# A change to a kernel

A Trainium2 kernel in raw Bass. Each change is traced through the code before it is run; then its result is given, and at the end why.

## The inputs

From the reference program:

~~~python
D_MODEL = 2048
BATCH = 1
SEQ = 256
DEPTH = 1
N_META = 16
CONV_W = D_MODEL // 2
N_CONV_GROUPS = 16
CONV_K = 3
RWKV_W = D_MODEL // 2
HEAD_N = 64
N_RWKV_HEADS = RWKV_W // HEAD_N
DECAY_LORA = 96
AAA_LORA = 96
GATE_LORA = 256
D_FF = 5632
FFN_K = 3
RMS_EPS = 1e-6
GN_EPS = 64e-5
DECAY_SCALE = math.exp(-0.5)
CONV_COLS = 3 * CONV_W
RWKV_COLS = 3 * RWKV_W + DECAY_LORA + AAA_LORA + GATE_LORA
IN_COLS = CONV_COLS + RWKV_COLS
N_MIXERS = 4
HEAD_DIM = 64
N_HEADS = D_MODEL // HEAD_DIM
N_KV_HEADS = N_HEADS // 4
GQA_GROUP = N_HEADS // N_KV_HEADS
WINDOW = 128
Q_BLOCK = 128
DIFF_HEADS = D_MODEL // (2 * HEAD_DIM)
DIFF_V_DIM = 2 * HEAD_DIM
HGRN_HEAD_DIM = 128
HGRN_HEADS = D_MODEL // HGRN_HEAD_DIM
HGRN_CHUNK = 64
IDX_HEADS = 16
IDX_DIM = 64
TOPK_MAX = 256
CONV_WIDTH = 3
NUM_BUCKETS = 32
MAX_DISTANCE = 128
N_SWA = len(range(0, DEPTH, N_MIXERS))
N_DIFF = len(range(1, DEPTH, N_MIXERS))
N_HGRN = len(range(2, DEPTH, N_MIXERS))
SWA_IN = sum(SWA_SPLITS)
def setup_inputs(seed=0):
    out = dict(first_inputs(seed))
    for name, value in second_inputs(seed + 1).items():
        if name != "x":
            out[name + "_2"] = value
    return out
def setup_inputs(seed=0):
    import zlib
    import numpy as np
    out = dict(_drawn_inputs(seed))
    spreads = {}
    factors = {'w_decay_up': 8.0, 'k_k': 7.489, 'ln_x_b': 3.223, 'swa_sinks_2': 5.346}
    for name, (base, spread) in spreads.items():
        noise = np.random.default_rng([zlib.crc32(name.encode()), seed]).standard_normal(out[name].shape)
        drawn = base * np.exp(spread * noise) if base else spread * noise
        out[name] = __import__('jax').numpy.asarray(drawn.astype(out[name].dtype))
    for name, factor in factors.items():
        out[name] = (out[name] * factor).astype(out[name].dtype)
    return out
~~~

## The kernel

This version passes the check below. Parts that the changes do not touch are left out, as marked.

~~~python
import math
from contextlib import ExitStack
import numpy as np
import concourse.bass as bass
from concourse import mybir
F32 = mybir.dt.float32
F32R = mybir.dt.float32r
ALU = mybir.AluOpType
ACT = mybir.ActivationFunctionType
P = 128
D = 2048
KT = D // P
SEQ = 256
N_META = 16
L = SEQ + N_META
D_FF = 5632
FT = D_FF // P
RW = D // 2
RT = RW // P
HEAD = 64
LORA = 96
N_HEADS = 32
QB = 128
DECAY_SCALE = math.exp(-0.5)
RMS_EPS = 1e-6
# ... lines 26 to 29 left out
TU = L - SEQ
PROJECTIONS = [("w_in", 13, 8), ("w_out", 4, 8), ("gate_up", 22, 8), ("down", 4, 22),
               ("in2", 6, 8), ("out2", 4, 8), ("up2", 22, 8), ("down2", 4, 22)]
FIRST, GROUPS, CHUNKS = {}, {}, {}
_n = 0
for _name, _g, _c in PROJECTIONS:
    FIRST[_name], GROUPS[_name], CHUNKS[_name] = _n, _g, _c
    _n += _g * _c
N_CHUNKS = _n
RING = 4
TWO = [(g, c) for c in range(6) for g in range(2)] + [(0, 6), (0, 7), (1, 6), (1, 7)]
# ... lines 41 to 47 stand in the diff
    _n += _w
N_VEC = _n
C = 64
CHUNK_LENGTHS = [64, 64, 64, 64, 16]
LEVELS = [6, 6, 6, 6, 4]
SLOTS_OF = [["gram", "turn"] + [part + str(l) for l in range(1, LEVELS[c]) for part in "PJ"] + ["update", "output"]
# ... lines 54 to 65 left out
FIRST_FILL = 7 * 8
# ... lines 67 to 80 left out
WEAVE_FIRST = FIRST["in2"] + 24
# ... lines 82 to 94 left out
    def add(self):
        self.n = self.n + 1
        return self.n
# ... lines 98 to 102 left out
def program(nc, d):
    with ExitStack() as ctx:
        def sem(name):
            return ctx.enter_context(nc.semaphore(name))
        base = [0]
        def at(name, shape, dt, offset):
            with ExitStack() as s:
                if offset:
                    s.enter_context(nc.sbuf_tensor(name + "_below", [P, offset // 4], F32))
                return s.enter_context(nc.sbuf_tensor(name, shape, dt))
        def persistent(name, shape, dt=F32):
            t = at(name, shape, dt, base[0])
            size = 4 * int(np.prod(shape[1:]))
            base[0] += -(-size // 32) * 32
            return t
        raw = persistent("raw", [P, RING, 2, 512])
        wh = persistent("wh", [P, RING, 2, 512], F32R)
        wl = persistent("wl", [P, RING, 2, 512], F32R)
        vec = persistent("vec", [P, N_VEC])
        ident = persistent("ident", [P, P])
        ones = persistent("ones", [P, P])
        bones = persistent("bones", [P, P])
        rstd = persistent("rstd", [P, L])
        rstd_post = persistent("rstd_post", [P, L])
        LENT = base[0] - 4 * L
        sq = persistent("sq", [P, 2, L])
        sq_sum = persistent("sq_sum", [P, L])
        sq_last = persistent("sq_last", [P, 4, L])
# ... lines 131 to 136 stand in the diff
            return at(name, shape, dt, R + offset)
        h = region("h", [P, KT, L], 0)
        xh = region("xh", [P, KT, L], 17408, F32R)
        xl = region("xl", [P, KT, L], 34816, F32R)
        x2 = region("x2", [P, KT, 2, SEQ], 17408, F32R)
# ... lines 142 to 163 left out
        table = region("table", [32, N_HEADS], 82816)
# ... lines 165 to 192 left out
        mix = region("mix", [P, KT, LG], 116000)
        gt = region("gt", [P, 4, LG], 52224)
        cv = region("cv", [P, 4, SEQ], 56352)
        sg = region("sg", [P, 4, SEQ], 60448)
        ut = region("ut", [P, 4, SEQ], 64544)
        av = region("av", [P, 4, SEQ], 68640)
# ... lines 199 to 204 stand in the diff
        vt = region("vt", [P, 2, 512], 76800)
        bias = region("bias", [P, N_HEADS, SEQ], 80896)
        yy = region("yy", [P, KT, 2, SEQ], 113664, F32R)
        y2h, y2l = yy[:, :, 0], yy[:, :, 1]
# ... lines 209 to 218 left out
        sinks, nsinks, negmax, rowsum, rdenom = small
        mix2 = region("mix2", [P, KT, SEQ], 52224)
        ps = ctx.enter_context(nc.psum_tensor("ps", [P, 8, 512], F32))
        landed = [sem(f"landed{i}") for i in range(RING)]
        high_ready, low_ready, chunk_used = sem("high_ready"), sem("low_ready"), sem("chunk_used")
# ... lines 224 to 230 left out
        x_high, x_low, h_ready = sem("x_high"), sem("x_low"), sem("h_ready")
        sq_ready, sq_added = sem("sq_ready"), sem("sq_added")
        last_sq, gained, eps_ready = sem("last_sq"), sem("gained"), sem("eps_ready")
# ... lines 234 to 236 left out
        group_read = sem("group_read")
        cv_ready, sg_ready, av_ready, act_high, act_low = (sem("cv_ready"), sem("sg_ready"), sem("av_ready"),
                                                           sem("act_high"), sem("act_low"))
        dve_step, z_edge_zero = sem("dve_step"), sem("z_edge_zero")
# ... lines 241 to 246 stand in the diff
                                                                    sem("out_half"), sem("state_half"), sem("old_out"))
        front_read, gate_done, gate_read = sem("front_read"), sem("gate_done"), sem("gate_read")
        gram_done, k_masked, b_masked = sem("gram_done"), sem("k_masked"), sem("b_masked")
        k_turned, am_turned, vb_turned, b_turned = (sem("k_turned"), sem("am_turned"), sem("vb_turned"),
# ... lines 251 to 270 left out
        G0, n = {}, 0
        for name, groups, _ in PROJECTIONS:
            G0[name] = n
            n += groups
        scratch = nc.dram_tensor("bias_rows", [N_HEADS, 384], F32, kind="Internal").ap()
        def vcol(name, i):
            return vec[:, bass.ds(VEC[name] + i, 1)]
# ... lines 278 to 289 stand in the diff
            n = TOKENS[name]
            if name in OUTPUTS:
                return [(0, 0, 0, n)]
            first = min(n, 512 - n)
            return [(0, n, 0, first)] + ([(1, n, first, n - first)] if first < n else [])
        def x_halves(name):
            return (x2[:, :, 0], x2[:, :, 1]) if name == "up2" else (xh, xl)
        def token_parts(name):
            parts = -(-TOKENS[name] // P)
            m = TOKENS[name] // parts
            return [(b, m * b, m) for b in range(parts)]
# ... lines 301 to 306 stand in the diff
        Z_BANK = [7] * LAST + [5]
        TA = T0[LAST - 1]
        TILE_HALF = [slice(0, 4), slice(4, 8)]
        def level(c, l):
            return sum(LEVELS[:c]) + l + 1
# ... lines 312 to 328 left out
        def _(sp):
            def tiles_in(j):
                sp.dma_start(h[:, 2 * j:2 * j + 2, :], d["ht"][:, 2 * j:2 * j + 2, :]).then_inc(h_landed[j], 16)
# ... lines 332 to 336 left out
            for name, groups, chunks in PROJECTIONS:
                weights = d[name]
                first = FIRST[name]
                if first == 0:
                    for j in range(RING):
                        if j == 1:
                            sp.wait_ge(h_landed[0], 16)
                        if j >= 2:
                            sp.wait_ge(landed[j - 2], 16)
                        if j == 0:
                            sp.dma_start(raw[:, 0, 0], weights[0, :, 0]).then_inc(half_landed, 16)
                            sp.dma_start(raw[:, 0, 1], weights[0, :, 1]).then_inc(landed[0], 16)
                            continue
                        sp.dma_start(raw[:, j], weights[j]).then_inc(landed[j], 16)
                        tiles_in(j)
                    later = constants
                    for n in range(RING, 4 * RING):
                        sp.wait_ge(low_ready, n - RING + 1)
                        sp.dma_start(raw[:, n % RING], weights[n]).then_inc(landed[n % RING], 16)
# ... lines 356 to 358 left out
                        for dst, src, sem_of in later[0:2]:
                            sp.dma_start(dst[:], d[src]).then_inc(sem_of, 16)
                        later = later[2:]
                        if n == 3 * RING - 1:
                            sp.dma_start(vec[:, KT:N_VEC], d["vec"][:, KT:N_VEC]).then_inc(vec_rest, 16)
                start = 4 if first == 0 else 0
                with sp.Fori(start, groups * chunks // RING) as i:
# ... lines 366 to 375 stand in the diff
            pool.wait_ge(z_edge_zero, 1)
            pool.memset(gn_eps[:], GN_EPS).then_inc(eps_ready, 1)
            pool.wait_ge(eps_ready, 1)
            pool.memset(eps[:], RMS_EPS).then_inc(eps_ready, 1)
            pool.memset(sq_last[:, 0, 0:P], 1.0).then_inc(spare_ready, 1)
            pool.wait_ge(eps_ready, 2)
            for s, (name, n) in enumerate(SUMS):
                q0 = SQ0[name]
                def add(k, slot):
                    pool.wait_ge(sq_ready, q0 + k + 1)
                    pool.wait_ge(sq_added, q0 + k)
                    pool.tensor_tensor(sq_sum[:, 0:n], sq_sum[:, 0:n], sq[:, slot, 0:n], ALU.add).then_inc(sq_added, 1)
# ... lines 388 to 395 left out
                if name == "in2":
                    pool.wait_ge(sinks_landed, 16)
                    pool.tensor_scalar(nsinks[:], sinks[:], -1.0, None, ALU.mult).then_inc(nsinks_ready, 1)
                    pool.wait_ge(nsinks_ready, 1)
                    for i in range(N_PAIRS):
# ... lines 401 to 403 left out
                        pool.tensor_copy(sc[:, i % 2, :, QB:2 * QB + 130:QB + 129],
                                         nsinks[:, first:first + 5:4].unsqueeze(2).broadcast_to([P, 2, 2])).then_inc(sink_ready, 1)
# ... lines 406 to 423 left out
        def _(act):
            def high(n, slot):
                if not isinstance(n, int):
                    act.wait_ge(landed[slot], (n - slot) * (16 // RING) + 16)
                    act.wait_ge(chunk_used, n - (RING - 1))
                else:
                    act.wait_ge(landed[slot], 16 * (n // RING + 1))
                    if n >= RING:
                        act.wait_ge(chunk_used, n - RING + 1)
                act.activation(wh[:, slot], raw[:, slot], ACT.Copy).then_inc(high_ready, 1)
            def highs(first, count, slot=0):
                if isinstance(first, int):
                    count = clamp(first, count)
                for c in range(count):
                    high(first + c, (slot + c) % RING)
            def clamp(first, count):
                return max(0, min(count, N_CHUNKS - first))
            def square(src, index, n):
                if index >= 2:
                    act.wait_ge(sq_added, index - 1)
                act.activation(sq[:, index % 2, 0:n], src, ACT.Square).then_inc(sq_ready, 1)
            def take_root(name):
                act.wait_ge(ss_done, SUM[name] + 1)
                if name in OUTPUTS:
                    n = TOKENS[name]
                    b, _, m = token_parts(name)[-1]
                    act.activation(root_column[0:m, 0:b + 1], ps[0:m, 0:b + 1, 0], ACT.Sqrt, scale=1.0 / D,
                                   bias=eps[0:m, 0:1]).then_inc(root_ready, 1)
                    highs(kept(name), 1, kept(name) % RING)
                    act.wait_ge(row_again, OUTPUTS.index(name) + 1)
                    act.activation(rstd_post[:, 0:n], ps[:, 2, 0:n], ACT.Copy).then_inc(rstd_ready, 1)
                    return
                for b, col, t, n in sum_parts(name):
                    last = act.activation(root[:, t:t + n], ps[:, b, col:col + n], ACT.Sqrt, scale=1.0 / D, bias=eps[:, 0:1])
                last.then_inc(root_ready, 1)
            def x_tile(name, k, t0, gain):
                n = TOKENS[name]
                act.activation(x_halves(name)[0][:, k, 0:n], h[:, k, t0:t0 + n], ACT.Copy, scale=vcol(gain, k)).then_inc(x_high, 1)
                if FIRST[name]:
                    square(h[:, k, t0:t0 + n], SQ0[name] + k, n)
            def opening(name, tile):
                first = FIRST[name]
                for c in range(8):
                    tile(2 * c)
                    if c == 0 and first == 0:
                        act.wait_ge(half_landed, 16)
                        act.activation(wh[:, 0, 0], raw[:, 0, 0], ACT.Copy).then_inc(half_high, 1)
# ... lines 471 to 475 left out
                    if c == 0:
                        act.wait_ge(landed[0], 16)
                        act.activation(wh[:, 0, 1], raw[:, 0, 1], ACT.Copy).then_inc(high_ready, 1)
# ... lines 479 to 494 left out
            def mix_group(name, g, src, n):
                if g == 3:
                    x = OUTPUTS.index(name)
                    for k in range(4):
                        if k < 3:
                            act.wait_ge(tile_done, 3 * x + k + 1)
                        else:
                            act.wait_ge(chunk_used, FIRST[name] + 4 * CHUNKS[name])
                        if k < 2:
                            square(ps[:, 4 + k, 0:n], SQ0[name] + KT - 4 + k, n)
                        else:
                            act.activation(sq_last[:, k - 2, 0:n], ps[:, 4 + k, 0:n], ACT.Square).then_inc(last_sq, 1)
                    return
                if name in WIDE:
                    b = 4 * (g % 2)
                    act.wait_ge(chunk_used, FIRST[name] + (g + 1) * CHUNKS[name])
                    act.activation(second[:], ps[:, b:b + 4, SEQ:2 * SEQ], ACT.Copy).then_inc(second_ready, 1)
                act.wait_ge(group_read, G0[name] + g + 1)
                for k in range(4 * g, 4 * g + 4):
                    square(src[:, k, :], SQ0[name] + k, n)
                act.wait_ge(sq_ready, SQ0[name] + 4 * g + 4)
                for k in range(4 * g, 4 * g + 4):
                    act.activation(src[:, k, :], src[:, k, :], ACT.Copy, scale=vcol(POST_GAIN[name], k)).then_inc(gained, 1)
            def kept(name):
                return min(FIRST[name] + 4 * CHUNKS[name] + RING - 1, N_CHUNKS)
            def plain(name, evacuate, skipped=0, stops={}, ahead=0, late=0):
                first, per = FIRST[name], CHUNKS[name]
                for g in range(skipped, GROUPS[name]):
                    start = first + g * per + RING
                    count = clamp(start, per)
                    if g == 0:
                        start, count = start + ahead, count + late - ahead
                    if g == 1:
                        start, count = start + late, count - late
                    if name in OUTPUTS and g == GROUPS[name] - 1:
                        count = min(count, per - 1)
                        act.activation(warmed[:, 2 + OUTPUTS.index(name):3 + OUTPUTS.index(name)], eps[:], ACT.Sqrt)
                    head = min(count, 1)
                    highs(start, head, start % RING)
                    if g and g - 1 not in stops:
                        evacuate(g - 1)
                    if count - head > 8:
                        more(start + head, count - head)
                    else:
                        highs(start + head, count - head, (start + head) % RING)
                    if g in stops:
                        evacuate(g)
                        stops[g]()
                evacuate(GROUPS[name] - 1)
            def more(first, count):
                slot = first % RING
# ... lines 546 to 618 left out
            def spread_of_y(c):
                n = CHUNK_LENGTHS[c]
                act.wait_ge(spread_done, c + 1)
                act.activation(ysq[c][:, :, 0:n], bank(7)[:, :, 0:n], ACT.Sqrt, scale=1.0 / HEAD,
                               bias=gn_eps[:, 0:1]).then_inc(yroot_ready, 1)
# ... lines 624 to 631 left out
            for c in range(N_RC):
# ... lines 633 to 661 left out
                act.activation(ub[:], bank(5), ACT.Copy).then_inc(u_ready, 1)
                refill(SLOT[c, "update"])
                act.wait_ge(y_done, c + 1)
                act.activation(by_half(kn[:, :, t0:t0 + n]), halves(6)[:, :, :, 0:n], ACT.Copy).then_inc(y_ready, 1)
# ... lines 666 to 670 left out
            act.activation(yrh[:, :, 0:TA - TG], yg[:, :, 0:TA - TG], ACT.Copy).then_inc(y_high, 1)
# ... lines 672 to 676 left out
            act.activation(yrh[:, :, TA - TG:LG], yg[:, :, TA - TG:LG], ACT.Copy).then_inc(y_high, 1)
            act.dma_start(h[:], d["ht"]).then_inc(h_again, 16)
            plain("w_out", lambda g: mix_group("w_out", g, mix, LG), ahead=4, late=4)
            take_root("w_out")
            def residual_tile(name, k, t0, gain, base):
                act.wait_ge(h_ready, base + k + 1)
                x_tile(name, k, t0, gain)
            def feed_forward(name, block2):
# ... lines 685 to 691 left out
                def activated(p):
                    act.wait_ge(av_ready, p + P0 + 1)
                    act.activation(acth[:, bass.ds(p * 4, 4), :], av[:], ACT.Copy).then_inc(act_high, 1)
                def low_halves(p, half):
                    act.wait_ge(chunk_used, p * 16 + (first + 8 + 8 * half))
                    act.wait_ge(group_read, p * 2 + (G0[name] + half - 1))
                    act.wait_ge(rstd_ready, SUM[name] + 1)
                    act.activation(ups[half][:], ps[:, 4 * half:4 * half + 4, SEQ:2 * SEQ], ACT.Copy).then_inc(ups_ready, 1)
# ... lines 700 to 726 left out
            act.dma_start(sinks[:], d["sinks"]).then_inc(sinks_landed, 16)
# ... lines 728 to 730 left out
            act.dma_start(bias[:], bias_src).then_inc(bias_landed, 16)
            highs(FIRST["in2"] + 19, 6, 3)
            act.wait_ge(v_turned, 1)
            act.activation(vt[:], ps[:, 6:8, :], ACT.Copy).then_inc(vt_ready, 1)
            highs(FIRST["in2"] + 25, 3, 1)
            def softmax_pair(i):
# ... lines 737 to 742 left out
                for e in range(2):
                    for b, cols in enumerate((slice(0, QB + 1), slice(QB + 1, SINKW))):
                        last = act.activation(pr[:, s, e, cols], sc[:, s, e, cols], ACT.Exp, scale=-1.0,
                                              bias=negmax[:, s, e, b:b + 1], accum_out=rowsum[:, s, e, b:b + 1])
# ... lines 747 to 749 left out
            def turn_out(i):
# ... lines 751 to 753 left out
                act.activation(pt[:, i % 2].rearrange("p t q -> p (t q)"),
                               ps[:, 6:8, :].rearrange("p b n -> p (b n)")[:, 0:6 * QB], ACT.Copy).then_inc(pt_ready, 1)
            def out_high(i):
                act.wait_ge(o_done, i + 1)
                act.activation(y2h[:, i], ps[:, 7, SEQ:2 * SEQ], ACT.Copy).then_inc(o_high, 1)
# ... lines 759 to 768 left out
                for n in WEAVE_USED[i][0]:
                    high(n + RING, n % RING)
            for n in WEAVE_USED[-1][1]:
                high(n + RING, n % RING)
            plain("out2", lambda g: mix_group("out2", g, mix2, SEQ), ahead=WOVEN_OUT)
# ... lines 774 to 781 stand in the diff
            def half_split(kk):
                dve.tensor_tensor(wl[:, 0, kk], raw[:, 0, kk], wh[:, 0, kk].bitcast(F32), ALU.subtract).then_inc((half_low, low_ready)[kk], 1)
            def low(n, slot):
                dve.wait_ge(high_ready, n + 1)
                dve.tensor_tensor(wl[:, slot], raw[:, slot], wh[:, slot].bitcast(F32), ALU.subtract).then_inc(low_ready, 1)
            def lows(first, count, slot=0):
                for c in range(count):
# ... lines 789 to 791 left out
            def more(first, count):
                slot = first % RING
# ... lines 794 to 796 left out
            def inverse_root(name, dst):
                s, n = SUM[name], TOKENS[name]
                dve.wait_ge(root_ready, s + 1)
                dve.reciprocal(dst[:, 0:n], root[:, 0:n]).then_inc(rstd_ready, 1)
                dve.wait_ge(rstd_ready, s + 1)
            def inverse_column_of(name):
                dve.wait_ge(root_ready, SUM[name] + 1)
                b, _, m = token_parts(name)[-1]
                dve.reciprocal(inverse_column[0:m, 0:b + 1], root_column[0:m, 0:b + 1]).then_inc(column_ready, 1)
                dve.wait_ge(row_done, OUTPUTS.index(name) + 1)
# ... lines 807 to 833 left out
            def plain(name, evacuate, skipped=0, stops={}, middles={}, ahead=0, late=0):
                first, per = FIRST[name], CHUNKS[name]
                for g in range(skipped, GROUPS[name]):
                    start = first + g * per + RING
                    count = clamp(start, per)
                    if g == 0:
                        start, count = start + ahead, count + late - ahead
                    if g == 1:
                        start, count = start + late, count - late
                    if name in OUTPUTS and g == GROUPS[name] - 1:
                        count = min(count, per - 1)
                    head = min(count, 1)
                    lows(start, head, start % RING)
                    if g and g - 1 not in stops:
                        evacuate(g - 1)
                    if count - head > 8:
                        more(start + head, count - head)
                    elif g in middles:
                        lows(start + head, 3, (start + head) % RING)
                        middles[g]()
                        lows(start + head + 3, count - head - 3, (start + head + 3) % RING)
                    else:
                        lows(start + head, count - head, (start + head) % RING)
                    if g in stops:
                        evacuate(g)
                        stops[g]()
                evacuate(GROUPS[name] - 1)
            def group_full(name, g):
                ahead = {("w_out", 0): 4, ("in2", 0): 6}.get((name, g), 0)
                dve.wait_ge(chunk_used, FIRST[name] + (g + 1) * CHUNKS[name] + ahead)
# ... lines 864 to 886 left out
            def z_shift(g):
# ... lines 888 to 890 left out
                dve.tensor_tensor(zd[:], z[:, 4 * g:4 * g + 4, 0:L], z[:, 4 * g:4 * g + 4, 1:L + 1],
                                  ALU.subtract).then_inc(dve_step, 1)
                dve.wait_ge(dve_step, steps.add())
                for k in range(4 * g, 4 * g + 4):
                    last = dve.scalar_tensor_tensor(z[:, k, 1:L + 1], zd[:, k % 4], vcol("mu", k), z[:, k, 1:L + 1],
                                                    ALU.mult, ALU.add)
# ... lines 897 to 919 left out
            def inverse_lengths(c, half):
                n, t0 = CHUNK_LENGTHS[c], T0[c]
                part = rkr[:, TILE_HALF[half], t0:t0 + n]
# ... lines 923 to 993 left out
            def conv_read(s):
# ... lines 995 to 997 left out
                half, part = divmod(g - 7, 3)
# ... lines 999 to 1016 left out
            def conv_rest(s):
                for age in range(4):
# ... lines 1019 to 1021 left out
                    half, part = divmod(g - 7, 3)
# ... lines 1023 to 1073 left out
            def inverse_spread(c, half):
                part = ysq[c][:, TILE_HALF[half], 0:CHUNK_LENGTHS[c]]
# ... lines 1076 to 1203 left out
            def mix_out(name, dst, n):
                def evacuate(g):
                    if g == 3:
                        for k in range(4):
                            if k < 2:
                                dve.wait_ge(sq_ready, SQ0[name] + KT - 4 + k + 1)
                            else:
                                dve.wait_ge(last_sq, 2 * OUTPUTS.index(name) + k - 1)
                            last = dve.tensor_scalar(dst[:, 4 * g + k, :], ps[:, 4 + k, 0:n], vcol(POST_GAIN[name], 4 * g + k),
                                                     None, ALU.mult)
                        last.then_inc(group_read, 1)
                        return
                    group_full(name, g)
                    if name in WIDE:
                        dve.wait_ge(second_ready, 3 * WIDE.index(name) + g + 1)
                        dve.tensor_tensor(dst[:, 4 * g:4 * g + 4, :], banks(g, 0, n), second[:], ALU.add).then_inc(group_read, 1)
                        return
                    dve.tensor_copy(dst[:, 4 * g:4 * g + 4, :], banks(g, 0, n)).then_inc(group_read, 1)
                return evacuate
# ... lines 1223 to 1226 left out
            def residual(src, n, t0, k, count, row=None):
                tiles, row = src[:, k:k + count, 0:n], over(rstd_post[:, 0:n] if row is None else row, count)
                dve.tensor_tensor(tiles, tiles, row, ALU.mult).then_inc(dve_step, 1)
                dve.wait_ge(dve_step, steps.add())
                dst = h[:, k:k + count, t0:t0 + n]
                dve.tensor_tensor(dst, dst, tiles, ALU.add).then_inc(h_ready, count)
# ... lines 1233 to 1267 left out
            def feed_forward(name, block2):
# ... lines 1269 to 1296 left out
                def upped(p):
# ... lines 1298 to 1300 left out
                    if block2:
                        if isinstance(p, int) and p == 0:
                            dve.tensor_tensor(gt[:, :, 2:2 + SEQ], ps[:, 4:8, 0:SEQ], over(rstd[:, 0:SEQ], 4),
                                              ALU.mult).then_inc(group_read, 1)
                            dve.wait_ge(group_read, p * 2 + (G0[name] + 2))
# ... lines 1306 to 1308 left out
                        dve.wait_ge(dve_step, steps.n)
                    else:
                        dve.tensor_tensor(ut[:], ps[:, 4:8, 0:SEQ], over(rstd[:, 2:2 + SEQ], 4), ALU.mult).then_inc(group_read, 1)
                        dve.wait_ge(group_read, p * 2 + (G0[name] + 2))
# ... lines 1313 to 1316 left out
                def split(p):
                    dve.wait_ge(av_ready, p + P0 + 1)
                    dve.wait_ge(act_high, p + P0 + 1)
                    dve.tensor_tensor(actl[:, bass.ds(p * 4, 4), :], av[:], acth[:, bass.ds(p * 4, 4), :].bitcast(F32),
                                      ALU.subtract).then_inc(act_low, 1)
# ... lines 1322 to 1344 left out
            dve.wait_ge(group_read, G0["in2"])
# ... lines 1346 to 1377 left out
            def normalise(i):
# ... lines 1379 to 1382 left out
                dve.reciprocal(rdenom[:, s], rowsum[:, s]).then_inc(sum_ready, 1)
# ... lines 1384 to 1391 left out
            for i in range(N_PAIRS + 2):
# ... lines 1393 to 1396 left out
                if i < N_PAIRS:
# ... lines 1398 to 1400 left out
                    if i % 4 == 0:
                        dve.wait_ge(group_read, G0["in2"] + 3 + i // 4)
# ... lines 1403 to 1413 left out
                low(n + RING, n % RING)
            plain("out2", mix_out("out2", mix2, SEQ), ahead=WOVEN_OUT)
            inverse_column_of("out2")
            dve.wait_ge(group_read, G0["up2"])
# ... lines 1418 to 1429 stand in the diff
                per = CHUNKS[name]
                chunks_of(name, g * per + FIRST[name], (FIRST[name] + parity * per) % RING, parity, moving, n,
                          range(per), before)
            def last_group(name, moving, n):
                per = CHUNKS[name]
                n0 = FIRST[name] + 3 * per
                pe.wait_ge(group_read, G0[name] + 2)
                for c in range(per):
                    pe.wait_ge(low_ready, n0 + c + 1)
                    slot = (n0 + c) % RING
                    order = [(kk, m) for kk in range(2) for m in range(4)]
                    if c == per - 1:
                        order = [(kk, m) for m in range(4) for kk in range(2)]
# ... lines 1443 to 1452 left out
                    last.then_inc(chunk_used, 1)
            def chunks_of(name, n0, slot0, parity, moving, n, rows, before=None, whole=True):
                per = CHUNKS[name]
                for c in rows:
                    if whole:
                        pe.wait_ge(low_ready, n0 + (c - rows[0] + 1))
                    slot = (slot0 + c - rows[0]) % RING
# ... lines 1460 to 1475 left out
                    last.then_inc(chunk_used, 1)
            def spare(b, count):
                for _ in range(count):
                    pe.matmul(ps[:, b, 3 * P:4 * P], ones[:], ones[:], start=True, stop=True)
            def square_sum(name):
                output = name in OUTPUTS
                if output:
                    pe.wait_ge(group_read, G0[name] + 3)
# ... lines 1484 to 1497 left out
                if output:
                    spare(3, 3)
                    pe.wait_ge(column_ready, OUTPUTS.index(name) + 1)
                    for row_bank, done in ((3, row_done), (2, row_again)):
                        for b, t, m in token_parts(name):
# ... lines 1503 to 1510 stand in the diff
                    group(name, parity, parity, moving, n, None if parity else before)
                pe.wait_ge(group_read, G0[name] + 1)
                group(name, 2, 0, moving, n)
                last_group(name, halves, n)
                square_sum(name)
            def open_two(name, moving, n):
                for x, (g, c) in enumerate(TWO):
# ... lines 1518 to 1530 left out
            def tile_and_half(k):
                pe.wait_ge(x_low, k + 1)
                if k == 1:
                    pe.wait_ge(low_ready, 1)
# ... lines 1535 to 1598 left out
            def fill(s):
                for x in FILL[s]:
                    n, kk = FIRST_FILL + x // 2, x % 2
# ... lines 1602 to 1612 left out
                    if kk == 0:
                        pe.wait_ge(low_ready, n + 1)
# ... lines 1615 to 1902 left out
            def down(name, p0):
                whole(name, lambda k: (act2[:, k], None), lambda k: (act2[:, k, 0], act2[:, k, 1]), SEQ,
                      lambda k: pe.wait_ge(act_low, p0 + k // 4 + 1))
# ... lines 1906 to 1911 left out
            pe.wait_ge(group_read, G0["in2"] + 1)
            in2_piece(2, 0, 8)
            pe.wait_ge(group_read, G0["in2"] + 2)
# ... lines 1915 to 1918 left out
            def fill_attention(part):
                for x in part:
                    n, kk = WEAVE_FIRST + x // 2, x % 2
                    if kk == 0:
                        pe.wait_ge(low_ready, n + 1)
                    if x < 48:
                        g, k = 3 + x // 16, x % 16
                        if k == 0:
                            pe.wait_ge(group_read, G0["in2"] + g)
                        hi, lo = xh[:, k, 0:SEQ], xl[:, k, 0:SEQ]
                    else:
                        k = x - 48
                        if k == 0:
                            pe.wait_ge(group_read, G0["out2"])
# ... lines 1933 to 1942 left out
                    if kk:
                        last.then_inc(chunk_used, 1)
            def scores(i):
# ... lines 1946 to 1948 left out
                if i % 4 == 1:
                    pe.wait_ge(group_read, G0["in2"] + 3 + g2)
# ... lines 1951 to 1991 left out
            n0 = FIRST["out2"] + WOVEN_OUT
            chunks_of("out2", n0, n0 % RING, 0, lambda k: (yy[:, k], None), SEQ, range(WOVEN_OUT, 8),
                      lambda k: pe.wait_ge(o_low, k + 1))
            pe.wait_ge(o_low, N_PAIRS)
            group("out2", 1, 1, lambda k: (yy[:, k], None), SEQ)
            pe.wait_ge(group_read, G0["out2"] + 1)
            group("out2", 2, 0, lambda k: (yy[:, k], None), SEQ)
# ... lines 1999 to 2005 stand in the diff
    rows, cols = w.shape
    w = w.reshape(rows // 256, 2, P, cols // 512, 512)
    return np.ascontiguousarray(w.transpose(3, 0, 2, 1, 4)).reshape(-1, P, 2, 512)
def _pad(w, axis, n):
    widths = [(0, 0)] * w.ndim
    widths[axis] = (0, n)
    return np.pad(w, widths)
# ... lines 2013 to 2015 left out
def _constants():
# ... lines 2017 to 2028 left out
    dist = np.arange(384) - (QB - 1)
    ok = (dist >= 0) & (dist < QB)
    near = np.maximum(dist, 0)
    far = np.log(np.maximum(near, 1).astype(np.float32) / np.float32(16)) / np.float32(math.log(8.0))
    bucket = np.where(near < 16, near, np.minimum(16 + (far * 16).astype(np.int32), 31))
    onehot = (np.arange(32)[:, None] == bucket[None, :]) & ok[None, :]
# ... lines 2035 to 2041 stand in the diff
    a = {k: np.asarray(v) for k, v in inputs.items()}
    hidden = np.concatenate([a["meta_tokens"], a["x"][0]], axis=0)
    conv, rwkv = a["w_in"][:, :3 * RW], a["w_in"][:, 3 * RW:]
    gate_b, gate_c, hx = np.split(conv, 3, axis=1)
    order = np.r_[RW:2 * RW, 0:RW, 2 * RW:3 * RW]
    columns = _lora_parts(rwkv[:, 3 * RW:], 1) + [rwkv[:, order]]
    for half in range(2):
        cut = slice(512 * half, 512 * half + 512)
        columns += [gate_c[:, cut], hx[:, cut], gate_b[:, cut]]
    gate, up = np.split(a["w_gate_up"], 2, axis=1)
    gate_up = np.stack([gate.reshape(D, -1, 512), up.reshape(D, -1, 512)], axis=2).reshape(D, -1)
    up2 = a["ffn_w_up_2"][0].reshape(D, 2, -1, 512).transpose(0, 2, 1, 3).reshape(D, -1)
    heads = a["swa_w_in_2"][0][:, :D].reshape(D, 4, 2, 4, HEAD).transpose(0, 1, 3, 2, 4).reshape(D, D)
# ... lines 2055 to 2061 stand in the diff
        return np.concatenate([w[[8 * g + c for g, c in TWO]], w[16:]])
    w_out = _chunks(a["w_out"])
    w_out = w_out[np.r_[0:4, 8:12, 4:8, 12:32]]
    arrays = {
        "ht": hidden.T.reshape(KT, P, L).transpose(1, 0, 2),
        "w_in": _chunks(np.concatenate(columns, axis=1)), "w_out": w_out, "gate_up": opened(_chunks(gate_up)),
        "down": _chunks(a["w_down"]), "in2": opened(_chunks(in2)), "out2": _chunks(out2), "up2": opened(_chunks(up2)),
# ... lines 2069 to 2075 stand in the diff
    named, d = {}, {}
    for name, v in arrays.items():
        v = np.ascontiguousarray(v)
        named[f"in_{name}"] = v
        d[name] = nc.dram_tensor(f"in_{name}", v.shape, mybir.dt.from_np(v.dtype), kind="ExternalInput").ap()
# ... lines 2081 to 2084 stand in the diff
~~~

## The check

Each version is built for the chip and then run in the instruction-level simulator with its race detector on. The run must end, and the outputs must be finite and agree with the reference within bounds. A version can fail by a data race, a semaphore race, a deadlock, NaN or inf, wrong values, a read of memory that it has not written, or a refusal by the build. The simulator fills memory that was never written with NaN and refuses most reads of bytes that still belong to an earlier tile.

## Change 1, to the kernel above

~~~diff
--- before.py
+++ after.py
@@ -41,7 +41,7 @@
 VEC = {}
 _n = 0
 for _name, _w in [("g_pre_mix", KT), ("g_post_mix", KT), ("g_pre_ffn", KT), ("g_post_ffn", KT),
-                  ("norm0", KT), ("norm1", KT), ("norm2", KT), ("norm3", KT), ("mu", 28), ("w0", RT),
+                  ("norm0", KT), ("norm1", KT), ("norm2", KT), ("mu", 28), ("w0", RT),
                   ("a0", RT), ("k_k", RT), ("k_a", RT), ("r_k", RT), ("ln_w", RT), ("ln_b", RT),
                   ("conv_w", 3 * RT), ("conv_ffn", 3 * FT), ("conv_ffn2", 6 * FT)]:
     VEC[_name] = _n
@@ -131,6 +131,9 @@
         root = at("root", [P, L], F32, base[0] - 4 * L)
         eps = persistent("eps", [P, 1])
         gn_eps = persistent("gn_eps", [P, 8])
+        squares = persistent("squares", [P, 2, 4])
+        partial = persistent("partial", [P, 2])
+        spread = persistent("spread", [P, 2])
         warmed = gn_eps
         R = base[0]
         def region(name, shape, offset, dt=F32):
@@ -199,6 +202,10 @@
         act2 = region("act2", [P, FT, 2, SEQ], 73216, F32R)
         acth, actl = act2[:, :, 0], act2[:, :, 1]
         mixf = region("mixf", [P, KT, SEQ], 52224)
+        ht = region("ht", [P, 2, D], 17408)
+        gain = region("gain", [P, D], 33792)
+        ft = region("ft", [P, 2, D], 52224)
+        spent = at("spent", [P, 512], F32, LENT)
         qf = region("qf", [P, KT, SEQ], 52224)
         kf = region("kf", [P, 4, SEQ], 68608)
         vf = region("vf", [P, 4, SEQ], 72704)
@@ -241,6 +248,10 @@
         yv_ready, y_high, y_low = sem("yv_ready"), sem("y_high"), sem("y_low")
         z_ready = sem("z_ready")
         stored, second_ready = sem("stored"), sem("second_ready")
+        h_turned, ht_ready, gain_landed, half_done = sem("h_turned"), sem("ht_ready"), sem("gain_landed"), sem("half_done")
+        squared, partial_ready, spread_root, spread_ready = (sem("squared"), sem("partial_ready"), sem("spread_root"),
+                                                             sem("spread_ready"))
+        ft_ready, out_ready = sem("ft_ready"), sem("out_ready")
         pre_act, pre_dve, pre_pe = sem("pre_act"), sem("pre_dve"), sem("pre_pe")
         exp_ready, fac_ready, bk_ready, zeroed = sem("exp_ready"), sem("fac_ready"), sem("bk_ready"), sem("zeroed")
         turn_half, k_half, z_half, out_half, state_half, old_out = (sem("turn_half"), sem("k_half"), sem("z_half"),
@@ -278,12 +289,12 @@
         def over(ap, tiles):
             return ap.unsqueeze(1).broadcast_to([ap.shape[0], tiles, ap.shape[1]])
         SUMS = [("w_in", L), ("w_out", LG), ("gate_up", LG), ("down", SEQ),
-                ("in2", SEQ), ("out2", SEQ), ("up2", SEQ), ("down2", SEQ)]
+                ("in2", SEQ), ("out2", SEQ), ("up2", SEQ)]
         SUM = {name: s for s, (name, _) in enumerate(SUMS)}
         TOKENS = dict(SUMS)
-        OUTPUTS = ("w_out", "down", "out2", "down2")
-        POST_GAIN = {"w_out": "g_post_mix", "down": "g_post_ffn", "out2": "norm1", "down2": "norm3"}
-        WIDE = ("down", "out2", "down2")
+        OUTPUTS = ("w_out", "down", "out2")
+        POST_GAIN = {"w_out": "g_post_mix", "down": "g_post_ffn", "out2": "norm1"}
+        WIDE = ("down", "out2")
         SQUARES = {name: KT - 2 if name in OUTPUTS else KT for name in SUM}
         SQ0 = {name: sum(SQUARES[x] for x, _ in SUMS[:s]) for name, s in SUM.items()}
         def sum_parts(name):
@@ -301,6 +312,7 @@
         root_column, inverse_column = root[:, 0:3], root[:, 4:7]
         XSPLIT = {"w_in": 0, "gate_up": 1, "in2": 2, "up2": 3}
         PAIRS = D_FF // 512
+        OUT_PARTS = [(0, 0, 1024), (0, 1024, D), (1, 0, 1024), (1, 1024, 1536), (1, 1536, D)]
         N_RC = len(CHUNK_LENGTHS)
         T0 = [sum(CHUNK_LENGTHS[:c]) for c in range(N_RC)]
         LAST = N_RC - 1
@@ -366,10 +378,10 @@
                     for j in range(RING):
                         sp.wait_ge(low_ready, i * RING + (first + j - RING + 1))
                         sp.dma_start(raw[:, j], weights[i * RING + j]).then_inc(landed[j], 16)
-            for k, tiles in ((0, 4), (4, 4), (8, 4), (12, 2), (14, 2)):
-                sp.wait_ge(h_ready, 16 * 3 + k + tiles)
-                sp.dma_start(d["out"][:, k:k + tiles, :], h[:, k:k + tiles, TU:L]).then_inc(stored, 16)
-            sp.wait_ge(stored, 16 * 5)
+            for x, (t, f0, f1) in enumerate(OUT_PARTS):
+                sp.wait_ge(out_ready, x + 1)
+                sp.dma_start(d["out"][:, t, f0:f1], ft[:, t, f0:f1]).then_inc(stored, 16)
+            sp.wait_ge(stored, 16 * len(OUT_PARTS))
         @block.gpsimd
         def _(pool):
             pool.memset(z[:, :, 0:1], 0.0).then_inc(z_edge_zero, 1)
@@ -774,8 +786,37 @@
             take_root("out2")
             opening("up2", lambda k: residual_tile("up2", k, TU, "norm2", 32))
             feed_forward("up2", True)
-            plain("down2", lambda g: mix_group("down2", g, mixf, SEQ), ahead=8)
-            take_root("down2")
+            act.wait_ge(chunk_used, FIRST["down2"])
+            act.dma_start(gain[:], bass.AP(d["gain"].tensor, 0, [[0, P], [1, D]])).then_inc(gain_landed, 16)
+            def rows_of_h(t):
+                act.wait_ge(h_turned, t + 1)
+                act.activation(ht[:, t], ps[:, 4:8, :].rearrange("p b n -> p (b n)"), ACT.Copy).then_inc(ht_ready, 1)
+            def square_rows(g, t):
+                if g + t:
+                    act.wait_ge(squared, 2 * g + t)
+                act.activation(spent[:], ps[:, 2 * g + t, :], ACT.Square, accum_out=squares[:, t, g:g + 1]).then_inc(squared, 1)
+            def squares_of_rows(g):
+                if g < 3:
+                    act.wait_ge(chunk_used, FIRST["down2"] + (g + 1) * CHUNKS["down2"])
+                    square_rows(g, 0)
+                    square_rows(g, 1)
+                    if g == 2:
+                        act.activation(warmed[:, 5:6], eps[:], ACT.Sqrt)
+                    return
+                act.wait_ge(partial_ready, 1)
+                for t in range(2):
+                    if t == 0:
+                        act.wait_ge(half_done, 1)
+                    else:
+                        act.wait_ge(chunk_used, N_CHUNKS)
+                    square_rows(g, t)
+                    act.wait_ge(squared, 7 + t)
+                    act.activation(spread[:, t:t + 1], squares[:, t, 3:4], ACT.Sqrt, scale=1.0 / D,
+                                   bias=partial[:, t:t + 1]).then_inc(spread_root, 1)
+            rows_of_h(0)
+            highs(FIRST["down2"] + 12, 1)
+            rows_of_h(1)
+            plain("down2", squares_of_rows, ahead=9)
         @block.vector
         def _(dve):
             steps = Count()
@@ -1418,12 +1459,38 @@
             opening("up2", residual_pairs("up2", mix2, SEQ, TU, "norm2"))
             dve.memset(gt[:, :, 0:2], 0.0)
             feed_forward("up2", True)
-            plain("down2", mix_out("down2", mixf, SEQ), ahead=8)
-            inverse_column_of("down2")
-            dve.wait_ge(group_read, G0["down2"] + 4)
-            dve.wait_ge(gained, 48)
-            for k, count in ((0, 4), (4, 4), (8, 4), (12, 2), (14, 2)):
-                residual(mixf, SEQ, TU, k, count, ps[:, 3, 0:SEQ])
+            def gain_rows(g, t):
+                part = slice(512 * g, 512 * g + 512)
+                dve.tensor_tensor(ft[:, t, part], ps[:, 2 * g + t, :], gain[:, part], ALU.mult).then_inc(ft_ready, 1)
+            def gained_rows(g):
+                if g < 3:
+                    group_full("down2", g)
+                    if g == 0:
+                        dve.wait_ge(gain_landed, 16)
+                    gain_rows(g, 0)
+                    gain_rows(g, 1)
+                    if g == 2:
+                        dve.wait_ge(squared, 6)
+                        dve.tensor_reduce(partial[:], squares[:, :, 0:3], mybir.AxisListType.X, ALU.add).then_inc(dve_step, 1)
+                        dve.wait_ge(dve_step, steps.add())
+                        dve.tensor_scalar(partial[:], partial[:], 1.0 / D, RMS_EPS, ALU.mult, ALU.add).then_inc(partial_ready, 1)
+                    return
+                dve.wait_ge(ht_ready, 2)
+                for t in range(2):
+                    if t == 0:
+                        dve.wait_ge(half_done, 1)
+                    else:
+                        dve.wait_ge(chunk_used, N_CHUNKS)
+                    gain_rows(g, t)
+                    dve.wait_ge(spread_root, t + 1)
+                    dve.reciprocal(spread[:, t:t + 1], spread[:, t:t + 1]).then_inc(spread_ready, 1)
+                    dve.wait_ge(spread_ready, t + 1)
+                    dve.wait_ge(ft_ready, 7 + t)
+                    for row, f0, f1 in OUT_PARTS:
+                        if row == t:
+                            dve.scalar_tensor_tensor(ft[:, t, f0:f1], ft[:, t, f0:f1], spread[:, t:t + 1], ht[:, t, f0:f1],
+                                                     ALU.mult, ALU.add).then_inc(out_ready, 1)
+            plain("down2", gained_rows, ahead=8)
         @block.tensor
         def _(pe):
             def group(name, g, parity, moving, n, before=None):
@@ -1503,8 +1570,7 @@
                             last = pe.matmul(ps[:, row_bank, t:t + m], inverse_column[0:m, b:b + 1].broadcast_to([m, P]),
                                              ident[0:m, 0:m], start=True, stop=True)
                         last.then_inc(done, 1)
-                    if name != "down2":
-                        spare(1, 7)
+                    spare(1, 7)
             def whole(name, moving, halves, n, before):
                 for parity in range(2):
                     pe.wait_ge(group_read, G0[name] + parity - 1)
@@ -1999,7 +2065,42 @@
             last_group("out2", lambda k: (yy[:, k, 0], yy[:, k, 1]), SEQ)
             square_sum("out2")
             feed_forward("up2")
-            down("down2", PAIRS)
+            def turn_h(t):
+                pe.wait_ge(group_read, G0["down2"])
+                pe.wait_ge(h_ready, 48)
+                if t:
+                    pe.wait_ge(ht_ready, t)
+                for k in range(KT):
+                    last = pe.transpose(ps[:, 4 + k // 4, P * (k % 4):P * (k % 4 + 1)],
+                                        h[:, k, TU + P * t:TU + P * (t + 1)], ident[:])
+                last.then_inc(h_turned, 1)
+            per = CHUNKS["down2"]
+            for g in range(4):
+                if g < 2:
+                    pe.wait_ge(group_read, G0["down2"] - 1)
+                if g == 2:
+                    pe.wait_ge(ht_ready, 2)
+                for c in range(per):
+                    n = FIRST["down2"] + g * per + c
+                    slot = n % RING
+                    if g == 0 and c in (9, 11):
+                        turn_h((c - 9) // 2)
+                    pe.wait_ge(low_ready, n + 1)
+                    order = [(kk, t) for kk in range(2) for t in range(2)]
+                    if (g, c) == (3, per - 1):
+                        order = [(kk, t) for t in range(2) for kk in range(2)]
+                    for x, (kk, t) in enumerate(order):
+                        k = 2 * c + kk
+                        if g == 0 and t == 0:
+                            pe.wait_ge(act_low, PAIRS + k // 4 + 1)
+                        tokens = slice(P * t, P * (t + 1))
+                        out = ps[:, 2 * g + t, :]
+                        pe.matmul(out, acth[:, k, tokens], wh[:, slot, kk, :], start=(k == 0), stop=False)
+                        pe.matmul(out, acth[:, k, tokens], wl[:, slot, kk, :], start=False, stop=False)
+                        last = pe.matmul(out, actl[:, k, tokens], wh[:, slot, kk, :], start=False, stop=(k == 2 * per - 1))
+                        if (g, c, x) == (3, per - 1, 1):
+                            last.then_inc(half_done, 1)
+                    last.then_inc(chunk_used, 1)
 def _features(v):
     return np.asarray(v).reshape(-1, P).T
 def _chunks(w):
@@ -2035,7 +2136,7 @@
     maskrow = np.broadcast_to(np.where(ok, 0.0, MASKED), (32, 384))
     return {"ident": np.eye(P), "ones": np.ones((P, P)), "bones": same_head, "lmask": lmask, "gmask": gmask,
             "identc": identc, "center": center, "reset": reset, "onehot": onehot, "maskrow": maskrow}
-_OUT = (P, KT, SEQ)
+_OUT = (P, 2, D)
 def kernel(**inputs):
     import concourse.bacc as bacc
     from concourse.bass_utils import run_bass_kernel_spmd
@@ -2055,7 +2156,7 @@
     in2 = np.concatenate([a["swa_w_in_2"][0][:, D:], heads], axis=1)
     out2 = a["swa_w_out_2"][0].reshape(4, 2, 4, HEAD, D).transpose(0, 2, 1, 3, 4).reshape(D, D)
     mu = np.concatenate(_lora_parts(a["mu_rwkv"][3 * RW:], 0) + [a["mu_rwkv"][order]])
-    vectors = [a["g_pre_mix"], a["g_post_mix"], a["g_pre_ffn"], a["g_post_ffn"], *a["norm_g_2"][0], mu, a["w0"], a["a0"],
+    vectors = [a["g_pre_mix"], a["g_post_mix"], a["g_pre_ffn"], a["g_post_ffn"], *a["norm_g_2"][0][0:3], mu, a["w0"], a["a0"],
                a["k_k"], a["k_a"], a["r_k"].reshape(-1), a["ln_x_w"], a["ln_x_b"], a["conv_w"].reshape(-1),
                a["conv_ffn"].reshape(-1), a["ffn_conv_2"][0].reshape(-1)]
     def opened(w):
@@ -2069,7 +2170,7 @@
         "down2": _chunks(a["ffn_w_down_2"][0]),
         "vec": np.concatenate([_features(v) for v in vectors], axis=1),
         "wdu": a["w_decay_up"], "aup": a["a_up"], "gup": a["g_up"].reshape(2, P, RW).transpose(1, 0, 2),
-        "table": a["rel_bias_table_2"], "sinks": np.broadcast_to(a["swa_sinks_2"][0], (P, N_HEADS)),
+        "gain": a["norm_g_2"][0][3:4], "table": a["rel_bias_table_2"], "sinks": np.broadcast_to(a["swa_sinks_2"][0], (P, N_HEADS)),
         **{k: np.asarray(v, np.float32) for k, v in _constants().items()},
     }
     nc = bacc.Bacc("TRN2", target_bir_lowering=False, num_devices=1, dynamic_dma_scratch_size=1024)
@@ -2081,4 +2182,4 @@
     d["out"] = nc.dram_tensor("out_0", _OUT, F32, kind="ExternalOutput").ap()
     program(nc, d)
     out = run_bass_kernel_spmd(nc, [named], core_ids=[0]).results[0]["out_0"]
-    return np.ascontiguousarray(out.transpose(1, 0, 2).reshape(D, SEQ).T)[None]
+    return np.ascontiguousarray(out.transpose(1, 0, 2).reshape(SEQ, D))[None]
~~~

### Trace

1. The diff in order:
- `VEC` loses `norm3` (16 columns of `vec`).
- Three persistent tensors `squares`, `partial`, `spread` are added before `R`.
- Regions `ht`, `gain`, `ft` and the overlay `spent` at `LENT` are added.
- Ten semaphores are added.
- `SUMS`, `OUTPUTS`, `POST_GAIN` and `WIDE` lose `down2`; `OUT_PARTS` is new.
- SP stores five slices of `ft` on `out_ready`.
- ACT loads `gain`, copies transposed `h` from banks 4 to 7, and squares banks 0 to 7 into `squares`.
- DVE multiplies banks 0 to 7 by `gain` into `ft`, then normalises and adds `ht`.
- PE drops one condition around `spare`, transposes `h`, and computes `down2` with tokens on partitions.
- The host output shape, vectors and the `gain` input change.

2. Space. `vec` goes from 632 to 616 columns: 2528 to 2464 bytes. The three small tensors add 32 bytes each, so `R` grows by 32. The printed persistent tensors add to 49152 + 2464 + 1536 + 2176 + 2176 + 1088 + 4352 + 64 + 96 = 63104. `act2` ends at 73216 + 90112 = 163328, so the top among printed regions is 226432. Active SBUF is 229376 and the build names a 1024-byte scratch, leaving about 1800. Regions in left-out lines cannot be added.

3. Overlays. `ht` covers 17408 to 33792 and `gain` 33792 to 41984, both over `x2` (to 50176). Is `x2` still read? ACT waits `chunk_used` 656 (`FIRST["down2"]`) before the `gain` DMA, so every `up2` matmul has completed. `ht` waits `h_turned`, which is later on PE, where matmuls complete in program order. `ft` covers 52224 to 68608, over `gt`, `cv`, `sg` and part of `ut`. Its first write waits `chunk_used` 678, after PE has waited `act_low` for all eleven pairs. `spent` covers `rstd_post` and 960 bytes of `sq`; their `up2` readers precede that point through `h_ready`, and through the sum that feeds `rstd`. This closes on the printed lines.

4. Weight pipeline. 656 % 4 = 0. Earlier code converts chunks up to 667 (`ahead=8`). `highs(FIRST["down2"] + 12, 1)` converts 668 in slot 0, which is 668 % 4, after `chunk_used` 665, meaning c = 0 to 8 are done. PE transposes before c = 9, so `rows_of_h(0)` can finish. At c = 11 `turn_h(1)` waits `ht_ready` 1, and chunk 667 is already converted without 669. ACT then starts at 669 (`ahead=9`), DVE at 668 (`ahead=8`). A middle trip, g = 1: high 682 needs `chunk_used` 679, which is chunk 678, converted within g = 0. The last trip: `clamp(726, 22)` is 18, ending at 743. No cycle appears.

5. PE banks and operands. g = 0 and 1 write banks 0 to 3 after `group_read` 74. `turn_h` writes banks 4 to 7 after 75, and g = 2, 3 write them after `ht_ready` 2. Each output is 128 tokens by 512 features, one whole bank, with `start` at k = 0 and `stop` at k = 43. `acth[:, k, tokens]` against `wh[:, slot, kk, :]` matches `_chunks`, row 256c + 128kk + p. On the last chunk the order is both kk for t = 0, then t = 1, so x = 1 finishes bank 6 and increments `half_done`; bank 7 is covered by `chunk_used` 744.

6. Statistics. `squared` reaches 6 after three groups and DVE waits for that before the reduction. `partial` becomes sum/D + eps, and ACT waits `partial_ready`. `Sqrt` of `squares[:, t, 3:4]`/D + `partial` waits `squared` 7 + t. DVE waits `spread_root`, `spread_ready` and `ft_ready` 7 + t before the final fused operation. The values agree with an RMS norm followed by the residual. `warmed[:, 5:6]` is the column that `down2` used before.

7. ACT and DVE on PSUM. ACT has `act.activation(spent[:], ps[:, 2 * g + t, :], ACT.Square, ...)`. DVE has `dve.tensor_tensor(ft[:, t, part], ps[:, 2 * g + t, :], gain[:, part], ALU.mult)`. Does anything order these two reads of one bank? For g = 0, ACT waits `chunk_used` 678 and DVE waits the same through `group_full`. DVE does not wait `squared` before `gain_rows`, and ACT never waits `ft_ready`. The wait on `squared` 6 in g = 2 comes after both `gain_rows` calls. Nothing orders the pair.

8. Could timing separate them? In g = 0, DVE first splits chunk 682 after ACT's conversion, so ACT may have left bank 0 by then. In g = 3 there is no such offset: ACT waits `partial_ready` and then `half_done` 1. DVE waits `ht_ready` 2, long met, and then `half_done` 1. With both engines at that wait, both start a 512-column read of bank 6, all 128 partitions, on the same increment. Both then also use `chunk_used` 744 for bank 7, though ACT's `squared` and `Sqrt` steps and DVE's reciprocal shift that pair.

9. Is a read against a read a fault? The Trainium skill's "PSUM — Partial Sum Buffer" page states that ScalarE read with VectorE read of one bank and quadrant raises `PSUM_COLLISION`, and that colliding readers mostly get wrong data. The old code orders such pairs: in `mix_out`, group 3, DVE waits `sq_ready` or `last_sq` before it reads `ps[:, 4 + k, 0:n]`. `square_sum` also makes the row twice, in banks 3 and 2, one for each reader. The new path has neither device.

10. Remaining places. `out_ready` reaches 5 in the order of `OUT_PARTS`, and SP stores the slices written. `gain` is (1, 2048), broadcast over 128 partitions and awaited by `gain_landed`. The host transposes (p, t, f) to token 128t + p. Whether a new semaphore name is rebound in left-out lines cannot be seen.

11. Weighing. Sums, layout, ring and overlays close. The open fault is the pair of unordered ScalarE and VectorE reads of the same PSUM bank, repeated for all eight banks and lined up by `half_done` in the last group. The forecast is a PSUM bank conflict. The doubt is whether the detector counts two reads, and the space margin is a small second risk.

Verdict before the run: it fails with a data race (chance of passing: 35 in 100).

### Result

The version failed with a data race.

~~~text
PsumBankConflict: PSUM bank conflict (core 0): DVE READ(ps) and the earlier Activation READ(ps) both use PSUM bank 0, partitions 0-31, and nothing orders them: the earlier instruction is Activation instruction #1207 and engine DVE is only synchronized with Activation instructions through #1206.
Prior Instruction I-2939 : ACT Activation wait:S[chunk_used]>=678 out=[dt.float32@spent_set:[[512, 128], [1, 512]], dt.float32@squares_set:[[8, 128], [1, 1]]] in=[dt.float32@ps_set:[[4096, 128], [1, 512]], 0, 1, 0] func=ActivationFunctionType.Square  update:S[squared]++1
Current Instruction I-5637 : DVE TensorTensor wait:S[gain_landed]>=16 out=[dt.float32@ft_set:[[4096, 128], [1, 512]]] in=[dt.float32@ps_set:[[4096, 128], [1, 512]], dt.float32@gain_set:[[2048, 128], [1, 512]]] op=AluOpType.mult  update:S[ft_ready]++1
~~~

## Trying a fix

Step 7 found this pair: Activation #1207 is the `Square` of bank 0 behind `chunk_used` 678, and the DVE TensorTensor is `gain_rows(0, 0)`, synchronised only through #1206. A wait in `gain_rows` for `squared` 2g + t + 1 orders all eight banks, both readers of the last group included.

~~~diff
--- before.py
+++ after.py
@@ -1462,4 +1462,5 @@
             def gain_rows(g, t):
                 part = slice(512 * g, 512 * g + 512)
+                dve.wait_ge(squared, 2 * g + t + 1)
                 dve.tensor_tensor(ft[:, t, part], ps[:, 2 * g + t, :], gain[:, part], ALU.mult).then_inc(ft_ready, 1)
             def gained_rows(g):
~~~

Each bank's square now completes before DVE reads that bank, and ACT does not return to it. No cycle appears: squares 1 to 6 need only `chunk_used` and earlier squares, and square 7 needs `partial_ready`, which DVE gives after six. ACT converts chunk 682 before evacuating group 0, so DVE's split ahead of its wait can finish. No memory is added. The main doubt is a later fault in the rest of `down2`, which the first run never reached. Chance of passing: 87 in 100.

The patched version passed the check.

The run confirms that ordering each DVE read after its own square passes the check; the patched version was not run on a chip. The patch cures the fault for all eight banks and gives up only the overlap of the two readers on one bank, which was the fault. In the last group the DVE waits on `half_done` and `chunk_used` are now implied by `squared`, and they do no harm. The printed code shows no other place to mend.

## Why change 1 failed

The rule is in the message, and the Trainium skill's "PSUM — Partial Sum Buffer" page agrees: two engines' accesses to one bank and quadrant need an order, reads against reads included. Before the change, groups 0 to 2 of `down2` had it from `second_ready`, and group 3 from `sq_ready` and `last_sq`.

A chip would be harmed whenever the reads overlap, likeliest at bank 6 (not run). At bank 0 DVE's preceding split of chunk 682 may separate them.

The trace in hindsight. The forecast of the failure was right. Step 7 decided it, and step 9 supplied the rule for two reads. The recounts hold: 63104 and 226432 bytes, `FIRST["down2"]` 656, `G0["down2"]` 75, the last conversion at 743. Step 8 placed the likeliest overlap at bank 6; the message names bank 0, because the checker needs only the missing order, not an actual overlap.

The first run settles that two reads count. The patched version keeps the same buffers and names, so its pass settles, for the check, the space margin and unprinted regions of step 2 and the possible rebinding of names in step 10. It also clears the rest of `down2`, which the first run never reached.

To carry over. When a change lets two engines access the same PSUM bank and 32-partition quadrant, reads included, check that one access is ordered after the other completes, by a direct wait or through a chain of waits. A shared wait on the matmul does not order its two readers.
